# A change to a kernel

A Trainium2 kernel in raw Bass. Each change is traced through the code before it is run; then its result is given, and at the end why.

## The inputs

From the reference program:

~~~python
D_MODEL = 2048
BATCH = 1
SEQ = 256
DEPTH = 1
H_A = 8
DQK_A = 128
DV_A = 256
D_A = H_A * DV_A
QK_A = H_A * DQK_A
CHUNK = 64
CONV_K = 4
H_B = 16
D_NOPE = 128
D_ROPE = 64
D_HQK = D_NOPE + D_ROPE
D_VB = 128
D_B = H_B * D_VB
Q_LORA = 512
KV_LORA = 512
Q_BLOCK = 128
ROPE_THETA = 10000.0
EPS = 1e-6
NEG_INF = -1e30
SPLIT_SIZES = (QK_A, QK_A, D_A, D_A, H_A, H_A, D_A, Q_LORA, KV_LORA, D_ROPE, D_B, D_MODEL, D_MODEL)
N_IN = sum(SPLIT_SIZES)
MIX_WIDTH = D_MODEL
FOURIER_WIDTH = MIX_WIDTH // 2
N_FOURIER_GROUPS = 4
FOURIER_GROUP_DIM = FOURIER_WIDTH // N_FOURIER_GROUPS
ATTN_WIDTH = MIX_WIDTH - FOURIER_WIDTH
HEAD_DIM = 128
N_HEADS = ATTN_WIDTH // HEAD_DIM
WINDOW_DILATIONS = ((128, 1), (512, 4), (2048, 16))
D_FF = 4 * D_MODEL
IN_WIDTH = FOURIER_WIDTH + 3 * ATTN_WIDTH
RMS_EPS = 1e-6
_drawn_inputs = setup_inputs
def setup_inputs(seed=0):
    out = dict(first_inputs(seed))
    for name, value in second_inputs(seed + 1).items():
        if name != "x":
            out[name + "_2"] = value
    return out
def setup_inputs(seed=0):
    import zlib
    import numpy as np
    out = dict(_drawn_inputs(seed))
    spreads = {}
    factors = {'norm_g': 6.729,
     'mlstm_norm_g': 31.607,
     'q_lat_g': 8.0,
     'kv_lat_g': 8.0,
     'q_norm_g': 8.0,
     'k_norm_g': 8.0,
     'norm_mix_g_2': 19.491,
     'norm_mlp_g_2': 19.856,
     'norm_final_g_2': 7.493}
    for name, (base, spread) in spreads.items():
        noise = np.random.default_rng([zlib.crc32(name.encode()), seed]).standard_normal(out[name].shape)
        drawn = base * np.exp(spread * noise) if base else spread * noise
        out[name] = __import__('jax').numpy.asarray(drawn.astype(out[name].dtype))
    for name, factor in factors.items():
        out[name] = (out[name] * factor).astype(out[name].dtype)
    return out
~~~

## The kernel

This version passes the check below. Parts that the changes do not touch are left out, as marked.

~~~python
import concourse.bass as bass
from concourse import mybir
from contextlib import ExitStack, contextmanager
import numpy as np
P = 128
TOK, TT = 256, 2
D = 2048
KT = D // P
CW = 512
H_A, DK_A, DV_A = 8, 128, 256
H_B, D_NOPE, D_ROPE, D_HQK = 16, 128, 64, 192
H_2, HD_2 = 8, 128
# ... lines 13 to 18 left out
PIECE = 2 * CW
RING = 4
NORM_FULL = 8
NORM_LORA = 2
NORM_UP = 4
UP_W = 256
# ... lines 25 to 31 stand in the diff
UNITS_IN = 1 + 4 * 6
PAIRS_IN = 7
GROUPS_IN = (1, 4)
SUM_AT_IN = [(2, 5)] + [(3, 5)] * 4 + [(2, 5)] * 2
ORDER_IN = [(0, 2, 1, 3, 5, 4, 6, 7) if at[0] == 2 else (0, 2, 3, 1, 5, 4, 6, 7) for at in SUM_AT_IN]
def _sum_units():
    units = [UNITS_IN + STEPS * p + i for p in range(PAIRS_IN) for i in SUM_AT_IN[p]]
    first = [UNITS_MLP + 32 * (q // 2) + 16 + STEPS * (q % 2) for q in range(PAIRS)]
    return units + [f + i for f in first for i in SUM_AT]
SUM_UNITS = _sum_units()
SUMS_IN = 2 * PAIRS_IN
def _pieces():
    where, first = [], []
    for u in range(UNITS):
        first.append(len(where))
        if u in SUM_UNITS:
            where += [(u, 0, PIECE, False), (u, PIECE, CW, False), (u, 0, PIECE, True), (u, PIECE, PIECE, True)]
        else:
            where += [(u, 0, PIECE, False), (u, PIECE, PIECE, False)]
    return where, first
WHERE, FIRST_PIECE = _pieces()
PIECES = len(WHERE)
DEEP = FIRST_PIECE[UNITS_MLP]
# ... lines 55 to 65 left out
    at = 0
# ... lines 67 to 77 left out
def _latent_groups():
    put = {(c, j): [] for c in range(15) for j in range(8)}
    for c, name in enumerate(LATENT):
        kind, m = name[0], int(name[1])
        later = {"r": (4, 5), "k": (3, 4, 5), "q": (0, 1), "v": ()}[kind]
        for part, n in enumerate(later):
            put[c + 1 + n // 2, n % 2].append((kind, m, part))
    for g, at in enumerate(((8, 0), (9, 0), (13, 0), (13, 1), (14, 0), (14, 1), (14, 3), (14, 4))):
# ... lines 86 to 91 left out
        self.n, self.reg, self.step = 0, None, 0
    def add(self, k=1):
        self.n += k
    def at(self, ahead=0):
        v = self.n + ahead
        return v if self.reg is None else self.reg * self.step + v
# ... lines 98 to 110 left out
def build(nc, stream, x_in, consts_in, early_in, params_in, pos_in, dft_in, alibi_in, fg_in, wf_in, z_store, ga_store, gb_store,
# ... lines 112 to 114 left out
    MUL, ADD, SUB, MAX, MIN = ALU.mult, ALU.add, ALU.subtract, ALU.max, ALU.min
    ctx = ExitStack()
    with ctx:
        base = 16512
        K = 1024
        def place(name, shape, dt, kb):
            return nc.alloc_sbuf_tensor_at(name, shape, dt, offset=base + int(kb * K))
        raw = place("raw", [P, RING, 2 * PIECE], f32, 0)
        w_hi = place("w_hi", [P, RING, PIECE], f32r, 32)
        w_lo = place("w_lo", [P, RING, PIECE], f32r, 48)
        a_both = place("a_both", [P, KT, 2, TOK], f32r, 64)
        a_hi, a_lo = a_both[:, :, 0, :], a_both[:, :, 1, :]
        nat = place("nat", [P, TT, D], f32, 96)
# ... lines 128 to 131 left out
        z1 = place("z1", [P, TT, D], f32, 160.25)
        z2 = place("z2", [P, TT, D], f32, 176.25)
        scr = place("scr", [P, D], f32, 160.25)
        qn_t = place("qn_t", [P, H_B, TOK], f32, 112)
        kn_t = place("kn_t", [P, H_B, TOK], f32, 128)
        yb = place("yb", [P, TT, D], f32, 144.25)
        qr_t = place("qr_t", [P, H_B // 2, TOK], f32, 160.25)
        kr_t = place("kr_t", [P, H_B // 2, TOK], f32, 168.25)
        v_b = place("v_b", [P, TT, D], f32, 176.25)
# ... lines 141 to 143 left out
        w_sum_vo = place("w_sum_vo", [P, 2, 2 * PIECE], f32, 160.25)
        w_sum_z = place("w_sum_z", [P, 2, 2 * PIECE], f32, 176.25)
        x_whole = place("x_whole", [P, CW], f32, 188.25)
        xs = place("xs", [P, 4, P], f32, 190.25)
        ga = place("ga", [P, TT, D], f32, 112)
        gb = place("gb", [P, TT, D], f32, 128)
# ... lines 150 to 154 left out
        shared_of = [place(f"shared{m}", [P, TT, 4 * D_ROPE], f32, kb) for m, kb in enumerate((84, 86, 84, 86))]
# ... lines 156 to 168 left out
        v2 = place("v2", [P, TT, H_2 * HD_2], f32, 160.25)
        uf = place("uf", [P, TT, FG * FD], f32, 168.25)
        alibi = place("alibi", [P, H_2, 2 * TOK], f32, 176.25)
        m_hi = place("m_hi", [P, KT, TOK], f32r, 112)
        m_lo = place("m_lo", [P, KT, TOK], f32r, 128)
        w_hi_end = place("w_hi_end", [P, RING, PIECE], f32r, 64)
# ... lines 175 to 185 stand in the diff
        lo_places += [w_lo_end[:, i, :] for i in range(RING)]
        e_at = 180.25
        early = place("early", [P, N_EARLY], f32, e_at)
        mrow = place("mrow", [8, 2, P + TOK], f32, e_at + 2)
        sm = place("sm", [P, TT, 80], f32, e_at + 5)
        tmp = place("tmp", [P, TT, 32], f32, e_at + 6)
        f_nat = place("f_nat", [P, TT, 8], f32, e_at + 7)
        lf = place("lf", [P, TT, 8], f32, e_at + 7.25)
        at = 192.25
        cst = place("cst", [P, N_CONSTS], f32, at)
        at += N_CONSTS * 4 / K
        par = place("par", [P, N_PARAMS], f32, at)
        at += N_PARAMS * 4 / K
        at = -(-at * K // 32) * 32 / K
# ... lines 200 to 205 stand in the diff
        def little(name, shape, dt=f32):
            nonlocal at
            n = 1
            for s in shape[1:]:
                n *= s
# ... lines 211 to 249 left out
        inv3_sq = little("inv3_sq", [P, TT])
        inv3_neg = little("inv3_neg", [P, TT])
# ... lines 252 to 257 left out
        proj = [proj_all[:, i, :] for i in range(4)]
# ... lines 259 to 261 left out
        parts = (tbank + [bank_a, bank_b], proj)
# ... lines 263 to 272 left out
        def sem(name):
            return ctx.enter_context(nc.semaphore(name))
        raw_landed = [sem(f"raw_landed{i}") for i in range(RING)]
        w_rounded = sem("w_rounded")
        w_rest = sem("w_rest")
        w_used = sem("w_used")
# ... lines 279 to 290 left out
        dve_seq = sem("dve_seq")
# ... lines 292 to 352 left out
        m_rest = sem("m_rest")
        fg_in_s = sem("fg_in_s")
        weighted = sem("weighted")
        tile_done = sem("tile_done")
        w_summed = sem("w_summed")
        ms_summed = sem("ms_summed")
        ms_rounded = sem("ms_rounded")
        ms_rest = sem("ms_rest")
        part_done = sem("part_done")
# ... lines 362 to 367 stand in the diff
        GATED_IN = 2 + 8 + 8
        def wait(eng, s, value):
            if not isinstance(value, int) or value > 0:
                eng.wait_ge(s, value)
        x_v = x_in.rearrange("(t p) d -> p t d", p=P)
# ... lines 373 to 375 left out
        def _(sp):
            ident_cols = CONSTS["ident"]
            sp.dma_start(cst[:, ident_cols], consts_in[:, ident_cols]).then_inc(ident_ready, 16)
            for c in range(4):
# ... lines 380 to 382 left out
                sp.dma_start(nat[:, :, cols], x_v[:, :, cols]).then_inc(x_ready[c], 16)
# ... lines 384 to 388 left out
            for u in range(RING, UNITS):
                sp.wait_ge(w_rest, FIRST_PIECE[u - RING] + 2)
                sp.dma_start(raw[:, u % RING, :], stream[u]).then_inc(raw_landed[u % RING], 16)
            sp.wait_ge(out_ready, 2)
            sp.dma_start(out_v[:, 0, :], nat[:, 0, :]).then_inc(stored, 16)
            for n, c in ((3, 3), (4, 0)):
                cols = slice(c * CW, (c + 1) * CW)
                sp.wait_ge(out_ready, n)
                sp.dma_start(out_v[:, 1, cols], nat[:, 1, cols]).then_inc(stored, 16)
            sp.wait_ge(stored, 16 * 4)
        @block.gpsimd
        def _(pool):
# ... lines 401 to 426 left out
            for i, r in enumerate((slice(64, P), slice(0, 64))):
# ... lines 428 to 439 left out
            pool.wait_ge(w_used, RING + FIRST_PIECE[1 + 4 * 30 + 14])
# ... lines 441 to 446 left out
            pool.wait_ge(w_used, RING + FIRST_PIECE[1 + 4 * 30 + 14 + 4 * 8] + 1)
            pool.dma_start(yb[:, :, :], x_v).then_inc(x_again, 16)
            pool.wait_ge(gated, GATED_IN + 8)
            pool.dma_start(alibi[:, :, :], alibi_in).then_inc(alibi_in_s, 16)
            pool.dma_start(dft[:, :, :], dft_in).then_inc(dft_in_s, 16)
# ... lines 452 to 459 stand in the diff
        def _(pe):
            piece, chunk, tr = Tally(), Tally(), Tally()
            by_act, by_dve = Tally(), Tally()
            used = {by_act: t_by_act, by_dve: t_by_dve}
            readers = []
# ... lines 465 to 487 left out
            def project(hi, lo, k0=0, pieces=NORM_FULL, slot=None, before=None, free=None):
# ... lines 489 to 491 left out
                else:
                    wait(pe, proj_read, chunk.at(-1) * 2)
                for j in range(pieces):
                    if before:
                        before(j)
                    pe.wait_ge(w_rest, piece.at(1))
# ... lines 498 to 507 left out
                    last.then_inc(w_used, 1)
# ... lines 509 to 528 left out
            pe.sem_inc(w_used, RING)
# ... lines 530 to 541 left out
            for j in range(2):
                pe.wait_ge(t_by_dve, 4 * j + 4)
                pe.wait_ge(w_rest, piece.at(1))
# ... lines 545 to 552 left out
                last.then_inc(w_used, 1)
# ... lines 554 to 595 left out
            def plain_step(kt, whole, hi, lo, first=False):
                for h in range(2):
                    pe.wait_ge(w_rest, piece.at(1))
# ... lines 599 to 603 left out
                    last.then_inc(w_used, 1)
                    piece.add()
            def sum_step(kt, whole, mixed, hi, lo, s_hi, s_lo, rest, first, end):
                t0, t1 = slice(0, P), slice(P, TOK)
                a, b = kt, kt + 1
                pe.wait_ge(w_rest, piece.at(1))
                product(mixed[0], hi[:, a, t0], lo[:, a, t0], *weights(0, 0), first=first, end=end)
                product(whole[0], hi[:, b, t0], lo[:, b, t0], *weights(0, 1)).then_inc(w_used, 1)
                piece.add()
                pe.wait_ge(ms_rest, rest)
                pe.wait_ge(w_rest, piece.at(1))
                product(whole[1], s_hi[:, 3, :], s_lo[:, 3, :], *weights(0, 0)).then_inc(w_used, 1)
                piece.add()
                pe.wait_ge(w_rest, piece.at(1))
                product(mixed[1], s_hi[:, 1, :], s_lo[:, 1, :], *weights(0, 0), first=first, end=end)
                product(mixed[3], s_hi[:, 0, :], s_lo[:, 0, :], *weights(0, 1), first=first, end=end).then_inc(w_used, 1)
                piece.add()
                pe.wait_ge(w_rest, piece.at(1))
                product(mixed[2], s_hi[:, 2, :], s_lo[:, 2, :], *weights(0, 0), first=first, end=end)
                product(whole[2], hi[:, b, t1], lo[:, b, t1], *weights(0, 1)).then_inc(w_used, 1)
                piece.add()
            def end_step(kt, whole, hi, lo):
                pe.wait_ge(w_rest, piece.at(2))
                for o in END_ORDER:
# ... lines 628 to 630 left out
                    if o != END_ORDER[-1]:
                        last.then_inc(part_done, 1)
                last.then_inc(w_used, 2)
                piece.add(2)
            def pair_in(p):
                whole, mixed = parts_in[p % 2], parts_in[1 - p % 2]
                at = SUM_AT_IN[p]
                if p:
                    pe.wait_ge(part_read, 5 * (p - 1) + 1)
# ... lines 640 to 642 left out
                for step in range(STEPS):
                    kt = 2 * ORDER_IN[p][step]
                    if step == at[0]:
                        if p:
                            pe.wait_ge(part_read, 5 * p)
# ... lines 648 to 772 left out
            y_tail, y_head, y_before = turn(nat, lambda g: pe.wait_ge(gated, GATED_IN + 2 * (g // 2 + 1)))
            projection(b_head, b_before, y_tail)
            r_tail, r_head, r_before = turn(nat, lambda g: pe.wait_ge(res_ready, 2 * (g // 2 + 1)))
# ... lines 776 to 779 left out
            def scores_2(h):
                wait(pe, s_read, H_B + h)
# ... lines 782 to 791 left out
            def values_2(h, n):
                pe.wait_ge(t_by_act, n)
                wait(pe, o_read, H_B + h)
# ... lines 795 to 828 left out
            def channels_dft(g):
                pe.wait_ge(f_ge, g + 1)
                wait(pe, f_re, g)
# ... lines 832 to 841 left out
            def fourier_map(g):
                pe.wait_ge(f_re, g + 1)
                wait(pe, f_lo, g)
# ... lines 845 to 875 left out
            m_tail, m_head, m_before = turn(nat, lambda g: pe.wait_ge(res_ready, 8 + 2 * (g // 2 + 1)))
            projection(mix_slot, mix_before, m_tail)
            up = Tally()
            def project_up(slot=None, before=None):
                banks = [proj[2 * (chunk.n % 2) + f] for f in range(2)]
                wait(pe, proj_read, chunk.at(-1) * 2)
                together = 1 if before else 2
                for j in range(0, NORM_UP, together):
# ... lines 884 to 887 left out
                    for i in range(together):
                        pe.wait_ge(w_rest, piece.at(1 + i))
# ... lines 890 to 892 left out
                    for i in range(together):
# ... lines 894 to 896 left out
                        last.then_inc(w_used, 1)
# ... lines 898 to 901 left out
            def project_last():
                wait(pe, proj_read, chunk.at(-1) * 2)
                begin = piece.n
                for t in range(TT):
                    for j in range(NORM_FULL):
                        s = place_of(begin + j)
                        if t == 0:
                            pe.wait_ge(w_rest, piece.at(1))
                            piece.add()
                        for k in range(2):
                            kt, cols = 2 * j + k, slice(k * CW, (k + 1) * CW)
                            mh, ml = m_hi[:, kt, t * P:(t + 1) * P], m_lo[:, kt, t * P:(t + 1) * P]
# ... lines 914 to 920 left out
            def pair(q):
                whole, mixed = parts[q % 2], parts[1 - q % 2]
                if q:
                    pe.wait_ge(part_read, 5 * (PAIRS_IN + q - 1) + 1)
                else:
                    pe.wait_ge(t_by_dve, by_dve.at())
                for step in range(STEPS):
                    if q % 2 == 0:
                        pe.wait_ge(m_rest, up.at() - UP_CHUNKS + step + 1)
                    if step == SUM_AT[0]:
                        if q % 2 == 0:
                            pe.wait_ge(proj_read, chunk.at() * 2)
                        else:
# ... lines 934 to 940 stand in the diff
                    else:
                        plain_step(2 * step, whole, m_hi, m_lo, first=step == 0)
            sums = Tally()
            sums.add(len(GROUPS_IN))
            for n in range(N_SLABS):
                for c in range(UP_CHUNKS):
                    up.add()
                    if n and c < 2:
                        pe.wait_ge(part_read, 5 * (PAIRS_IN + 2 * n - 1) + (3, 5)[c])
# ... lines 950 to 956 left out
                else:
                    pe.wait_ge(part_read, 5 * (PAIRS_IN + PAIRS - 1) + 1)
                    project(m_hi, m_lo)
                    project_last()
                sums.add(len(SUM_AT))
            assert piece.n == PIECES, (piece.n, PIECES)
        @block.scalar
        def _(act):
            piece, done, chunk, tr, seq = Tally(), Tally(), Tally(), Tally(), Tally()
            sums = Tally()
            A = nc.scalar.activation
            def chain(ins):
                ins.then_inc(act_seq, 1)
                seq.add()
                act.wait_ge(act_seq, seq.at())
            def split(n=1):
                for _ in range(n):
# ... lines 974 to 976 left out
                    if piece.n == FIRST_PIECE[u]:
                        act.wait_ge(raw_landed[u % RING], (u // RING + 1 if piece.reg is None else piece.cycle(2 * RING)) * 16)
                    src = raw[:, u % RING, at:at + width]
                    if summed:
                        i = SUM_UNITS.index(u)
# ... lines 982 to 984 left out
                    if not (deep and piece.n >= PIECES - RING):
                        act.wait_ge(w_used, piece.at(RING + 1 - RING_DEEP if deep else 1))
                    s = place_of(piece.n) if piece.reg is None else piece.n % RING
                    A(hi_places[s][:, 0:width], src, ACT.Copy).then_inc(w_rounded, 1)
# ... lines 989 to 996 left out
            def banks():
                act.wait_ge(w_used, done.at(RING))
# ... lines 999 to 1015 left out
            def square_sum(junk, src, dst):
                wait(act, sumsq, sums.at())
# ... lines 1018 to 1029 left out
            A(stg2[:, 0, 0:TOK], banks()[0][:, 0:TOK], ACT.Copy).then_inc(proj_read, 2)
            def exp_slot(j):
# ... lines 1032 to 1035 left out
                if j == 7:
                    act.wait_ge(m_sum, 1)
                    A(expm[:, :, :], expm[:, :, :], ACT.Exp, scale=-1.0).then_inc(m_exp, 1)
# ... lines 1039 to 1052 left out
            def round_x_sums(i):
                act.wait_ge(ms_summed, i + 1)
                A(xs_hi[:, i, :, :], xs[:, :, :], ACT.Copy).then_inc(ms_rounded, 1)
# ... lines 1056 to 1065 left out
            def take_v(p, n):
                act.wait_ge(whole_added, 4 * (p + 1))
                for t in range(TT):
                    A(v_columns(t, 2 + n), joined[:, 2 * t + n, :].rearrange("p (h d) -> p h d", h=2), ACT.Copy,
                      scale=inv1[:, t:t + 1]).then_inc(proj_read, 1)
# ... lines 1071 to 1073 left out
            def take_o(p, n):
                act.wait_ge(whole_added, 4 * (p + 1))
                for t in range(TT):
                    if n == 0:
                        act.wait_ge(gated, tiles.at(2))
                        A(stg[:, t, :], joined[:, 2 * t, :], ACT.Sigmoid, scale=inv1[:, t:t + 1]).then_inc(proj_read, 1)
                    else:
                        A(stg2[:, t, :], joined[:, 2 * t + 1, :], ACT.Sigmoid, scale=inv1[:, t:t + 1]).then_inc(sig, 1)
                if n:
                    tiles.add(2)
            def take_z(p, n):
                act.wait_ge(whole_added, 4 * (p + 1))
                for t in range(TT):
                    act.wait_ge(gated, tiles.at(2))
                    A((stg, stg2)[n][:, t, :], joined[:, 2 * t + n, :], ACT.Sigmoid, scale=inv1[:, t:t + 1]).then_inc(sig, 1)
# ... lines 1089 to 1092 left out
            def pair_in(p):
                for step in range(STEPS):
                    def slot(j):
# ... lines 1096 to 1101 left out
                        if step == SUM_AT_IN[p][-1] + 1 and j == 0:
                            act.wait_ge(w_used, done.at(RING))
                            if p >= 5:
                                act.wait_ge(gated, tiles.at(2))
                            A(joined[:, 0, :], parts_in[1 - p % 2][0][:, :], ACT.Copy).then_inc(m_copied, 1)
                    pieces(4 if step in SUM_AT_IN[p] else 2, slot=slot)
                chunk.add(2)
            for i in range(2):
                pieces(slot=conv_slot if i == 0 else None)
                for t, b in enumerate(banks()):
                    A(v_columns(t, i), b[:, :].rearrange("p (h d) -> p h d", h=2), ACT.Copy,
                      scale=inv1[:, t:t + 1]).then_inc(proj_read, 1)
# ... lines 1114 to 1182 left out
            def place_key(h):
                if h < H_B:
                    act.wait_ge(t_by_act, copied.at())
                    r = slice(64 * (h % 2), 64 * (h % 2) + 64)
                    A(k_rot[h % 2][r, :], kr_t[r, h // 2, :], ACT.Copy).then_inc(k_rot_ready, 1)
            def heads_b(n):
                h, odd = divmod(n, 2)
                if not odd and h >= 0:
                    b = transposed()
                    wait(act, o_done, h - 1)
                    copied.add()
                    A(stg2[:, h % 2, 0:384], b[:, 0:384], ACT.Copy).then_inc(t_by_act, 1)
# ... lines 1195 to 1203 left out
            def squares(c):
# ... lines 1205 to 1208 left out
                wait(act, squared, before - 1)
                for t in range(TT):
                    A(squares_of[name][:, t, :], proj[t0 + t][:, :], ACT.Square,
                      scale=(inv_cq if name[0] in "rq" else inv_ckv)[:, t:t + 1]).then_inc(proj_read, 1)
            for c, name in enumerate(LATENT):
# ... lines 1214 to 1224 left out
                if name[0] == "v":
# ... lines 1226 to 1228 left out
                    A(v_b[:, 1, m * CW:(m + 1) * CW], banks()[1][:, :], ACT.Copy, scale=inv_ckv[:, 1:2]).then_inc(proj_read, 1)
# ... lines 1230 to 1237 left out
            for c in range(4):
# ... lines 1239 to 1245 left out
                for t, b in enumerate(banks()):
                    A(nat[:, t, c * CW:(c + 1) * CW], b[:, :], ACT.Copy).then_inc(proj_read, 1)
            act.wait_ge(g_in[0], 16)
            act.wait_ge(g_in[1], 16)
            for c in range(4):
                def slot(j, c=c):
# ... lines 1252 to 1255 left out
                    if j == 6:
                        act.wait_ge(gated, GATED_IN + 2 * c)
                        for t in range(TT):
                            A(stg[:, t, :], ga[:, t, c * CW:(c + 1) * CW], ACT.Sigmoid).then_inc(sig, 1)
                            A(stg2[:, t, :], gb[:, t, c * CW:(c + 1) * CW], ACT.Sigmoid).then_inc(sig, 1)
# ... lines 1261 to 1290 left out
            def heads_2(n):
                h, odd = divmod(n, 2)
                if not odd and h >= 0:
                    b = transposed()
                    wait(act, o_done, H_B + h - 1)
                    A(stg2[:, h % 2, :], b[:, :], ACT.Copy).then_inc(t_by_act, 1)
# ... lines 1297 to 1304 left out
            for i in range(2):
# ... lines 1306 to 1313 left out
                for t, b in enumerate(banks()):
                    A(v2[:, t, i * CW:(i + 1) * CW], b[:, :], ACT.Copy, scale=inv2[:, t:t + 1]).then_inc(proj_read, 1)
            for c in range(2):
# ... lines 1317 to 1321 left out
                if c:
                    slot(NORM_FULL - 1)
                    done.add(1)
                for t, b in enumerate(banks()):
                    A(uf[:, t, c * CW:(c + 1) * CW], b[:, :], ACT.Copy, scale=inv2[:, t:t + 1]).then_inc(proj_read, 1)
            split()
            high(a_hi, 4)
            def dft_out(g):
                wait(act, f_r, g - 1)
                act.wait_ge(f_g, g + 1)
                A(g_sb[:, g % 2, :, :].rearrange("p a b -> p (a b)"), proj[g][:, :], ACT.Copy, scale=1.0 / FD).then_inc(f_ge, 1)
            def mapped(g):
                act.wait_ge(f_y, g + 1)
                A(a_hi[:, 8 + 2 * g:10 + 2 * g, :], bank_b[:, :].rearrange("p (a b) -> p a b", a=2),
                  ACT.Copy).then_inc(f_hi, 1)
# ... lines 1337 to 1356 left out
                pieces(slot=slot)
                chunk.add()
            def round_hidden(c):
                act.wait_ge(up_squared, up.at(c + 1))
                A(m_hi[:, 2 * c:2 * c + 2, :].rearrange("p a b -> p (a b)"), stg2[:, c % 2, :],
# ... lines 1362 to 1368 stand in the diff
            def pair(q):
                for step in range(STEPS):
                    def slot(j):
                        if q % 2 == 0 and step == 0 and j == 0:
                            round_hidden(UP_CHUNKS - 1)
# ... lines 1374 to 1383 stand in the diff
            split(RING_DEEP - RING)
            for n in range(N_SLABS):
# ... lines 1386 to 1392 stand in the diff
                            round_sums(SUM_AT.index(c - 1))
                        if n == 0 and c == 0:
                            if j == 1:
                                turn_head(2, "mlp_g")
                                turn_head(3, "mlp_g")
# ... lines 1398 to 1400 left out
                    act.wait_ge(w_used, done.at(RING))
                    b = proj_all[:, 2 * (chunk.n % 2):2 * (chunk.n % 2) + 2, TOK:2 * TOK]
                    A(stg[:, c % 2, :].rearrange("p (f t) -> p f t", f=2), b, ACT.Copy).then_inc(crossed, 1)
                    chunk.add()
                pair(2 * n)
                if n < N_SLABS - 1:
                    pair(2 * n + 1)
                up.add(UP_CHUNKS)
# ... lines 1409 to 1415 stand in the diff
            pieces(slot=lambda j: res_squares(2, 18) if j == 3 else None)
            chunk.add()
            for t in range(TT):
                act.wait_ge(res_ready, 19 + t)
                square_sum(stg2[:, t, :], nat[:, t, 3 * CW:4 * CW], ss2[:, t, 3:4])
# ... lines 1421 to 1423 left out
            A(nat[:, 1, cols], nat[:, 1, cols], ACT.Copy, scale=inv4[:, 1:2]).then_inc(out_ready_act, 1)
            act.wait_ge(out_ready_act, 1)
            act.dma_start(out_v[:, 1, cols], nat[:, 1, cols]).then_inc(stored, 16)
        @block.vector
        def _(dve):
            piece, done, chunk, tr, seq, his = (Tally() for _ in range(6))
            V = nc.vector
            def chain(ins):
                ins.then_inc(dve_seq, 1)
                seq.add()
                dve.wait_ge(dve_seq, seq.at())
            def split(n=1):
                for _ in range(n):
# ... lines 1437 to 1441 left out
                    if summed:
                        src = w_sums(SUM_UNITS.index(u))[:, at:at + width]
                    dve.wait_ge(w_rounded, piece.at(1))
                    V.tensor_tensor(lo_places[s][:, 0:width], src, hi_places[s][:, 0:width].bitcast(f32),
                                    SUB).then_inc(w_rest, 1)
                    if u + 1 in SUM_UNITS and piece.n == FIRST_PIECE[u]:
                        sum_weights(u + 1)
                    piece.add()
            def sum_weights(u):
                i = SUM_UNITS.index(u)
# ... lines 1452 to 1454 left out
                if i > 1:
                    dve.wait_ge(w_rest, FIRST_PIECE[SUM_UNITS[i - 2]] + 4)
# ... lines 1457 to 1467 left out
            def banks():
                dve.wait_ge(w_used, done.at(RING))
# ... lines 1470 to 1536 left out
            def gates_slot(j):
# ... lines 1538 to 1546 left out
                if j == 1:
                    dve.wait_ge(gate_ln, 1)
                    V.scalar_tensor_tensor(lf[:, :, :], sm[:, :, 72:80], 0.0, lf[:, :, :], MIN, SUB).then_inc(lf_ready, 1)
                if j == 2:
                    dve.wait_ge(f_sum, 1)
                    chain(V.tensor_copy(f_nat[:, :, :], bank_a[:, 0:16].rearrange("p (t h) -> p t h", t=2)))
                    V.tensor_tensor(a_nat[:, :, :], sm[:, :, 64:72], f_nat[:, :, :], SUB).then_inc(a_ready, 1)
# ... lines 1554 to 1561 left out
                if j == 5:
# ... lines 1563 to 1566 left out
                    V.tensor_tensor(pick[:, :], cst[:, 0:8], cst[:, 32:40], ADD).then_inc(dve_seq, 1)
                    seq.add()
                    chain(V.tensor_copy(m_parts[0:8, :], m))
                    V.tensor_tensor(m_parts[32:40, :], m, m_parts[0:8, :].bitcast(f32), SUB).then_inc(m_row, 1)
# ... lines 1571 to 1577 left out
            def conv_slot(j, i):
                if j in (1, 3):
                    j //= 2
                    wait(dve, qk_ready, 2 * i)
# ... lines 1582 to 1584 left out
                    for n in range(4):
                        for f in range(2):
# ... lines 1587 to 1593 left out
                            if n < 3:
                                last.then_inc(dve_seq, 1)
                                seq.add()
                        if n < 3:
                            dve.wait_ge(dve_seq, seq.at())
# ... lines 1599 to 1656 left out
            def join_mixed(p, part):
                mixed, m = parts_in[1 - p % 2], joined
# ... lines 1659 to 1668 left out
            def join_whole(p):
                whole = parts_in[p % 2]
# ... lines 1671 to 1845 left out
            def heads_b(n):
                h, odd = divmod(n, 2)
                if not odd:
# ... lines 1849 to 1859 left out
                    V.tensor_reduce(nmax[:, h % 2, 0:1], s[:, 0:P], AX.X, MAX, negate=True).then_inc(dve_seq, 1)
# ... lines 1861 to 1893 left out
            for c in range(4):
                def slot(j, c=c):
# ... lines 1896 to 1899 left out
                    if j == 7:
                        for t in range(TT):
                            y = nat[:, t, c * CW:(c + 1) * CW]
                            dve.wait_ge(sig, 8 + 8 + 4 * c + 2 * t + 2)
                            V.tensor_tensor(y, y, stg[:, t, :], MUL).then_inc(dve_seq, 1)
                            seq.add()
                pieces(slot=slot)
                for t, b in enumerate(banks()):
                    y = nat[:, t, c * CW:(c + 1) * CW]
                    V.tensor_tensor(stg2[:, t, :], b[:, :], stg2[:, t, :], MUL).then_inc(proj_read, 1)
                    dve.wait_ge(proj_read, chunk.at(-1) * 2 + t + 1)
                    dve.wait_ge(dve_seq, seq.at())
                    V.tensor_tensor(y, y, stg2[:, t, :], ADD).then_inc(gated, 1)
# ... lines 1913 to 1968 left out
            def mapped(g):
                dve.wait_ge(f_hi, g + 1)
                k = slice(8 + 2 * g, 10 + 2 * g)
                V.tensor_tensor(a_lo[:, k, :], bank_b[:, :].rearrange("p (a b) -> p a b", a=2),
                                a_hi[:, k, :].bitcast(f32), SUB).then_inc(f_lo, 1)
            def real_part(g):
                dve.wait_ge(f_r, g + 1)
                wait(dve, f_y, g)
# ... lines 1977 to 1980 left out
                V.tensor_tensor(re_sb[:, :, 1:FD // 2], a, b, SUB)
# ... lines 1982 to 1995 left out
            for c in range(4):
                pieces(slot=last_maps if c == 0 else
                       (lambda j: turn_tail(j, "mlp_g")) if c == 3 else None)
                add_chunk(c, nat)
            def rest_of_hidden(c):
                dve.wait_ge(m_rounded, up.at(c + 1))
                V.tensor_tensor(m_lo[:, 2 * c:2 * c + 2, :].rearrange("p a b -> p (a b)"), stg2[:, c % 2, :],
                                m_hi[:, 2 * c:2 * c + 2, :].rearrange("p a b -> p (a b)").bitcast(f32),
                                SUB).then_inc(m_rest, 1)
            def sum_hidden(c):
                dve.wait_ge(up_squared, up.at(c + 1))
                wait(dve, ms_rest, ms_sums.at(SUM_AT.index(c)))
                m = stg2[:, c % 2, :].rearrange("p (b c) -> p b c", b=4)
                V.tensor_tensor(ms[:, 0, :], m[:, 0, :], m[:, 1, :], ADD)
                chain(V.tensor_tensor(ms[:, 1, :], m[:, 1, :], m[:, 3, :], SUB))
                chain(V.tensor_tensor(ms[:, 2, :], m[:, 3, :], ms[:, 0, :], SUB))
# ... lines 2012 to 2051 stand in the diff
                        if q % 2 == 0 and step == 0 and j == 1:
# ... lines 2053 to 2062 stand in the diff
                    o = nat[:, t, c * CW:(c + 1) * CW]
                    V.scalar_tensor_tensor(o, b[:, :], inv3_sq[:, t:t + 1], o, MUL, ADD).then_inc(res_ready, 1)
                    res.add()
                    dve.wait_ge(res_ready, res.at())
                    dve.sem_inc(proj_read, 1)
            def weigh(c):
                dve.wait_ge(fg_in_s, 16)
                dve.wait_ge(sumsq, 22 + 2 * (c + 1))
                y = nat[:, :, c * CW:(c + 1) * CW]
                V.tensor_tensor(y, y, fg[:, c * CW:(c + 1) * CW].unsqueeze(1).to_broadcast([P, TT, CW]),
                                MUL).then_inc(weighted, 1)
            up, ms_sums = Tally(), Tally()
            ms_sums.add(len(GROUPS_IN))
            split(RING_DEEP - RING)
            for n in range(N_SLABS):
                for c in range(UP_CHUNKS):
                    def slot(j):
                        if c and j == 2:
                            rest_of_hidden(c - 1)
                        if c - 1 in SUM_AT and j == 1:
                            sum_hidden(c - 1)
                        if c - 1 in SUM_AT and j == 3:
                            rest_of_sums(SUM_AT.index(c - 1))
# ... lines 2086 to 2090 left out
                        if n == 0 and c == 2 and j == 0:
                            dve.wait_ge(pow_done, 20)
                            chain(V.tensor_tensor(inv3_sq[:, :], inv3[:, :], inv3[:, :], MUL))
                            chain(V.tensor_scalar(inv3_neg[:, :], inv3_sq[:, :], -1.0, None, MUL))
                    pieces(NORM_UP, slot=slot)
                    dve.wait_ge(crossed, up.at(c + 1))
                    b = proj_all[:, 2 * (chunk.n % 2):2 * (chunk.n % 2) + 2, 0:TOK]
                    s = stg2[:, c % 2, :]
                    V.tensor_tensor(s.rearrange("p (f t) -> p f t", f=2), b,
                                    stg[:, c % 2, :].rearrange("p (f t) -> p f t", f=2), ADD).then_inc(proj_read, 2)
# ... lines 2101 to 2106 left out
                up.add(UP_CHUNKS)
                ms_sums.add(len(SUM_AT))
# ... lines 2109 to 2111 left out
            def last_chunk(t):
                dve.wait_ge(tile_done, t + 1)
                y = nat[:, t, 3 * CW:4 * CW]
                V.scalar_tensor_tensor(y, proj[2 * (chunk.n % 2) + t], inv3_sq[:, t:t + 1], y, MUL, ADD).then_inc(res_ready, 1)
# ... lines 2116 to 2121 left out
                V.scalar_tensor_tensor(y, y, inv4[:, t:t + 1], fg[:, 3 * CW:4 * CW], MUL, MUL).then_inc(out_ready, 1)
            last_chunk(0)
            dve.wait_ge(weighted, 3)
            V.tensor_scalar(nat[:, 0, 0:3 * CW], nat[:, 0, 0:3 * CW], inv4[:, 0:1], None, MUL).then_inc(out_ready, 1)
            last_chunk(1)
            V.tensor_scalar(nat[:, 1, 0:CW], nat[:, 1, 0:CW], inv4[:, 1:2], None, MUL).then_inc(out_ready, 1)
# ... lines 2128 to 2138 left out
    for step in range(STEPS):
# ... lines 2140 to 2143 left out
def _stream(i):
# ... lines 2145 to 2147 left out
    parts = []
# ... lines 2149 to 2158 left out
    for kind, part in (("q", uq[:, :, :D_NOPE]), ("r", uq[:, :, D_NOPE:]), ("k", ukv[:, :, :D_NOPE]),
                       ("v", ukv[:, :, D_NOPE:])):
# ... lines 2161 to 2238 left out
~~~

## The check

Each version is built for the chip and then run in the instruction-level simulator with its race detector on. The run must end, and the outputs must be finite and agree with the reference within bounds. A version can fail by a data race, a semaphore race, a deadlock, NaN or inf, wrong values, a read of memory that it has not written, or a refusal by the build. The simulator fills memory that was never written with NaN and refuses most reads of bytes that still belong to an earlier tile. The race detector takes semaphore waits and drains, with what follows from them, as order. Queue order serves between TensorE's matmuls and transposes, except in the row-tile case below; on another engine it does not order a compute instruction's write after an earlier compute instruction's read, whatever the distance. It also counts as data races, when nothing orders them, two engines on one PSUM bank and 32-partition quadrant, reads included; two matmuls from different row tiles of one tiling mode into one bank and quadrant; and two Pool instructions in which different Q7 cores both read or both write the same 16 partitions, the cores being counted from each operand's start partition. A wait on an engine's compute instruction covers its earlier compute instructions. Most reads of SBUF or PSUM bytes last written under another tensor's name are refused, padding included.

## Change 1, to the kernel above

~~~diff
--- before.py
+++ after.py
@@ -25,7 +25,7 @@
 UP_CHUNKS = D // UP_W
 UNITS = 1 + 4 * (4 + 4 + 8 + 4 + 2 + 8) + 14 + 4 * (4 + 4 + 4) + 4 * 8 + 4 * 4 + 4 * N_SLABS * 8
 STEPS = 8
-SUM_AT = (1, 2, 3)
+SUM_AT = (1, 2, 4, 5)
 PAIRS = 2 * N_SLABS - 1
 END_ORDER = (2, 3, 0, 1)
 UNITS_MLP = UNITS - N_SLABS * 32
@@ -175,11 +175,12 @@
         w_lo_end = place("w_lo_end", [P, RING, PIECE], f32r, 80)
         w_hi_deep = place("w_hi_deep", [P, 2, PIECE], f32r, 144.25)
         w_lo_deep = place("w_lo_deep", [P, 2, PIECE], f32r, 152.25)
-        ms_hi = place("ms_hi", [P, len(SUM_AT), 4, P], f32r, 160.25)
-        ms_lo = place("ms_lo", [P, len(SUM_AT), 4, P], f32r, 160.25 + 2 * len(SUM_AT))
-        ms = place("ms", [P, 4, P], f32, 160.25 + 4 * len(SUM_AT))
-        w_sum = place("w_sum", [P, 2, 2 * PIECE], f32, 162.25 + 4 * len(SUM_AT))
-        fg = place("fg", [P, D], f32, 162.25 + 4 * len(SUM_AT))
+        ms_at = [160.25 + 4 * i for i in range(3)] + [190.25]
+        ms_hi = [place(f"ms_hi{i}", [P, 4, P], f32r, ms_at[i]) for i in range(len(SUM_AT))]
+        ms_lo = [place(f"ms_lo{i}", [P, 4, P], f32r, ms_at[i] + 2) for i in range(len(SUM_AT))]
+        ms = place("ms", [P, 4, P], f32, 172.25)
+        w_sum = place("w_sum", [P, 2, 2 * PIECE], f32, 174.25)
+        fg = place("fg", [P, D], f32, 174.25)
         hi_places = [w_hi[:, i, :] for i in range(RING)] + [w_hi_deep[:, i, :] for i in range(2)]
         hi_places += [w_hi_end[:, i, :] for i in range(RING)]
         lo_places = [w_lo[:, i, :] for i in range(RING)] + [w_lo_deep[:, i, :] for i in range(2)]
@@ -200,6 +201,7 @@
         stg = place("stg", [P, TT, CW], f32, at)
         stg2 = place("stg2", [P, TT, CW], f32, at + 4)
         at += 8
+        drain = {2: stg2[:, 1, :], 3: stg[:, 0, :], 0: stg2[:, 0, :], 1: stg[:, 1, :]}
         x_of["k1"] = x_of["k3"] = stg
         squares_of = {"r0": stg2, "r1": sq_odd, "k0": stg2, "k1": sq_odd, "k2": stg2, "q0": sq_odd, "k3": stg2,
                       "q1": sq_odd, "q2": stg2, "q3": sq_last}
@@ -362,6 +364,10 @@
         part_read = sem("part_read")
         m_copied = sem("m_copied")
         whole_added = sem("whole_added")
+        mixed_scaled = sem("mixed_scaled")
+        mixed_in = sem("mixed_in")
+        mixed_added = sem("mixed_added")
+        whole_in = [sem(f"whole_in{o}") for o in range(4)]
         out_ready = sem("out_ready")
         out_ready_act = sem("out_ready_act")
         stored = sem("stored")
@@ -452,8 +458,20 @@
             pool.dma_start(wf[:, :, :, :], wf_in).then_inc(dft_in_s, 16)
             power(inv2[:, :], ms1[:, :], TT)
             power(inv3[:, :], ms1[:, :], TT)
-            pool.wait_ge(w_rest, FIRST_PIECE[SUM_UNITS[-1]] + 4)
-            pool.dma_start(fg[:, :], fg_in).then_inc(fg_in_s, 16)
+            for q in range(PAIRS):
+                if q == PAIRS - 1:
+                    pool.wait_ge(w_rest, FIRST_PIECE[SUM_UNITS[-1]] + 4)
+                    pool.dma_start(fg[:, :], fg_in).then_inc(fg_in_s, 16)
+                n1 = 2 * (q % 2)
+                out_of = lambda o: nat[:, o // 2, (n1 + o % 2) * CW:(n1 + o % 2 + 1) * CW]
+                pool.wait_ge(mixed_scaled, q + 1)
+                pool.dma_start(out_of(0), drain[0], accum_op=ADD).then_inc(mixed_in, 16)
+                pool.wait_ge(mixed_added, q + 1)
+                for i, o in enumerate(END_ORDER):
+                    pool.wait_ge(part_read, 5 * (PAIRS_IN + q) + 2 + i)
+                    if o == 0:
+                        pool.wait_ge(mixed_in, 16 * (q + 1))
+                    pool.dma_start(out_of(o), drain[o], accum_op=ADD).then_inc(whole_in[o], 16)
             for t in range(TT):
                 power(inv4[:, t:t + 1], ms1[:, t:t + 1], 1)
         @block.tensor
@@ -934,7 +952,7 @@
                             pe.wait_ge(part_read, 5 * (PAIRS_IN + q))
                     if step in SUM_AT:
                         i = SUM_AT.index(step)
-                        sum_step(2 * step, whole, mixed, m_hi, m_lo, ms_hi[:, i], ms_lo[:, i], sums.at(i + 1), i == 0,
+                        sum_step(2 * step, whole, mixed, m_hi, m_lo, ms_hi[i], ms_lo[i], sums.at(i + 1), i == 0,
                                  i == len(SUM_AT) - 1)
                     elif step == STEPS - 1:
                         end_step(2 * step, whole, m_hi, m_lo)
@@ -1362,7 +1380,21 @@
                   ACT.Copy).then_inc(m_rounded, 1)
             def round_sums(i):
                 act.wait_ge(ms_summed, ms_sums.at(i + 1))
-                A(ms_hi[:, i, :, :], ms[:, :, :], ACT.Copy).then_inc(ms_rounded, 1)
+                A(ms_hi[i][:, :, :], ms[:, :, :], ACT.Copy).then_inc(ms_rounded, 1)
+            def wait_drains(q):
+                for o in END_ORDER:
+                    act.wait_ge(whole_in[o], 16 * q)
+            def drain_whole(q):
+                for i, o in enumerate(END_ORDER):
+                    if i < 3:
+                        act.wait_ge(part_done, 3 * (PAIRS_IN + q) + i + 1)
+                    else:
+                        act.wait_ge(w_used, done.at(RING + 2))
+                    if o == 3:
+                        act.wait_ge(mixed_added, q + 1)
+                    if o == 0:
+                        act.wait_ge(mixed_in, 16 * (q + 1))
+                    A(drain[o], parts[q % 2][o][:, :], ACT.Copy, scale=inv3_sq[:, o // 2:o // 2 + 1]).then_inc(part_read, 1)
             def chunk_squares(c):
                 for t in range(TT):
                     square_sum(stg2[:, t, :], nat[:, t, c * CW:(c + 1) * CW], ss2[:, t, c:c + 1])
@@ -1374,10 +1406,15 @@
                         if step == SUM_AT[-1] + 1 and j == 0:
                             act.wait_ge(w_used, done.at(RING))
                             if q % 2:
-                                act.wait_ge(part_read, 5 * (PAIRS_IN + q - 1) + 1)
+                                wait_drains(q)
                             else:
                                 act.wait_ge(proj_read, chunk.at() * 2)
-                            A(stg[:, 0, :], parts[1 - q % 2][0][:, :], ACT.Copy).then_inc(m_copied, 1)
+                                act.wait_ge(m_rest, up.at(UP_CHUNKS))
+                            m = parts[1 - q % 2][0][:, :]
+                            A(drain[0], m, ACT.Copy, scale=inv3_sq[:, 0:1]).then_inc(mixed_scaled, 1)
+                            A(stg[:, 0, :], m, ACT.Copy).then_inc(m_copied, 1)
+                    if step == STEPS - 1:
+                        drain_whole(q)
                     pieces(4 if step in SUM_AT else 2, slot=slot)
             up, ms_sums = Tally(), Tally()
             ms_sums.add(len(GROUPS_IN))
@@ -1386,7 +1423,7 @@
                 for c in range(UP_CHUNKS):
                     def slot(j):
                         if n and c == 0 and j == 3:
-                            act.wait_ge(part_read, 5 * (PAIRS_IN + 2 * n))
+                            wait_drains(2 * n)
                         if c and j == 1:
                             round_hidden(c - 1)
                         if c - 1 in SUM_AT and j == 3:
@@ -1409,7 +1446,7 @@
                 ms_sums.add(len(SUM_AT))
             def slot(j):
                 if j in (3, 5):
-                    act.wait_ge(part_read, 5 * (PAIRS_IN + PAIRS))
+                    wait_drains(PAIRS)
                     chunk_squares((j - 3) // 2)
             pieces(slot=slot)
             chunk.add()
@@ -2012,40 +2049,31 @@
                 V.tensor_tensor(ms[:, 3, :], m[:, 2, :], ms[:, 2, :], ADD).then_inc(ms_summed, 1)
             def rest_of_sums(i):
                 dve.wait_ge(ms_rounded, ms_sums.at(i + 1))
-                V.tensor_tensor(ms_lo[:, i, :, :], ms[:, :, :], ms_hi[:, i, :, :].bitcast(f32), SUB).then_inc(ms_rest, 1)
+                V.tensor_tensor(ms_lo[i][:, :, :], ms[:, :, :], ms_hi[i][:, :, :].bitcast(f32), SUB).then_inc(ms_rest, 1)
             def add_mixed(q, part):
                 mixed, n1 = parts[1 - q % 2], 2 * (q % 2)
                 out = lambda t, n: nat[:, t, (n1 + n) * CW:(n1 + n + 1) * CW]
                 u, w = stg[:, 0, :], stg[:, 1, :]
                 if part == 0:
                     dve.wait_ge(w_used, done.at(RING))
-                    wait(dve, part_read, 5 * (PAIRS_IN + q))
                     dve.wait_ge(m_copied, PAIRS_IN + q + 1)
-                    V.scalar_tensor_tensor(out(0, 0), u, inv3_sq[:, 0:1], out(0, 0), MUL, ADD).then_inc(dve_seq, 1)
+                    if q % 2:
+                        dve.wait_ge(whole_in[1], 16 * q)
+                    if q > 1:
+                        for o in END_ORDER:
+                            dve.wait_ge(whole_in[o], 16 * (q - 1))
+                    chain(V.tensor_tensor(u, mixed[2][:, :], u, ADD))
+                    V.tensor_tensor(w, mixed[1][:, :], u, ADD).then_inc(dve_seq, 1)
                     seq.add()
-                    chain(V.tensor_tensor(u, mixed[2][:, :], u, ADD))
-                    chain(V.tensor_tensor(w, mixed[1][:, :], u, ADD))
-                if part == 1:
-                    chain(V.tensor_tensor(u, mixed[3][:, :], u, ADD))
-                    V.scalar_tensor_tensor(out(0, 1), w, inv3_neg[:, 0:1], out(0, 1), MUL, ADD).then_inc(dve_seq, 1)
+                else:
+                    dve.wait_ge(dve_seq, seq.at())
+                    V.tensor_tensor(u, mixed[3][:, :], u, ADD).then_inc(dve_seq, 1)
                     seq.add()
-                    chain(V.scalar_tensor_tensor(out(1, 0), u, inv3_neg[:, 1:2], out(1, 0), MUL, ADD))
-                if part == 2:
+                    chain(V.scalar_tensor_tensor(out(0, 1), w, inv3_neg[:, 0:1], out(0, 1), MUL, ADD))
                     V.tensor_tensor(w, mixed[1][:, :], u, ADD).then_inc(part_read, 1)
+                    V.scalar_tensor_tensor(out(1, 0), u, inv3_neg[:, 1:2], out(1, 0), MUL, ADD)
                     dve.wait_ge(part_read, 5 * (PAIRS_IN + q) + 1)
-                    V.scalar_tensor_tensor(out(1, 1), w, inv3_sq[:, 1:2], out(1, 1), MUL, ADD).then_inc(dve_seq, 1)
-                    seq.add()
-            def add_whole(q):
-                whole, n1 = parts[q % 2], 2 * (q % 2)
-                dve.wait_ge(dve_seq, seq.at())
-                for i, o in enumerate(END_ORDER):
-                    t, n = o // 2, o % 2
-                    if i < 3:
-                        dve.wait_ge(part_done, 3 * (PAIRS_IN + q) + i + 1)
-                    else:
-                        dve.wait_ge(w_used, done.at(RING + 2))
-                    y = nat[:, t, (n1 + n) * CW:(n1 + n + 1) * CW]
-                    V.scalar_tensor_tensor(y, whole[o][:, :], inv3_sq[:, t:t + 1], y, MUL, ADD).then_inc(part_read, 1)
+                    V.scalar_tensor_tensor(out(1, 1), w, inv3_sq[:, 1:2], out(1, 1), MUL, ADD).then_inc(mixed_added, 1)
             def pair(q):
                 for step in range(STEPS):
                     def slot(j):
@@ -2053,10 +2081,6 @@
                             rest_of_hidden(UP_CHUNKS - 1)
                         if step == SUM_AT[-1] + 1:
                             add_mixed(q, j)
-                        if step == SUM_AT[-1] + 2 and j == 0:
-                            add_mixed(q, 2)
-                    if step == STEPS - 1:
-                        add_whole(q)
                     pieces(4 if step in SUM_AT else 2, slot=slot)
             def add_scaled(c):
                 for t, b in enumerate(banks()):
~~~

### Trace

1. Hunks in order.
- `SUM_AT` goes from `(1, 2, 3)` to `(1, 2, 4, 5)`, so piece tables and sum units grow.
- `ms_hi`, `ms_lo` become lists at 160.25, 164.25, 168.25 and 190.25 KiB, `ms_lo` 2 KiB higher; `ms` is at 172.25, `w_sum` and `fg` at 174.25.
- `drain` maps outputs 0..3 to the halves of `stg2` and `stg`.
- New semaphores: `mixed_scaled`, `mixed_in`, `mixed_added`, `whole_in[4]`.
- Pool: a loop over pairs issues accumulating DMAs from `drain[o]` into `nat`.
- PE: list indexing only.
- ACT: `round_sums`, `wait_drains`, `drain_whole`, and a scaled copy of mixed[0]; three `part_read` waits become `wait_drains`.
- DVE: `add_mixed` has two parts, `add_whole` is removed.

2. Piece counts. A slab has 32 units: 16 up, then 8 and 8, for two pairs in every slab but the last. `_sum_units` adds each `SUM_AT` entry to the first unit of a pair, and `WHERE` follows it. ACT and DVE both use `4 if step in SUM_AT else 2`; PE takes 4 pieces in `sum_step` and 2 in its other steps. A pair has 4*4 + 4*2 = 24 pieces on each. `sum_weights(u + 1)` is called at the first piece of the unit before, for steps 0, 1, 3 and 4. `end` falls at i = 3, step 5, and the mixed banks are read from step 6. The counts agree.

3. Space. Each `ms_*` tile is 512 fp32 = 2048 bytes. The first three pairs end at 172.25, `ms` at 174.25, `w_sum` (16 KiB) at 190.25, `ms_hi[3]` at 192.25. `ms_lo[3]` takes 192.25 to 194.25, and `cst` starts at 192.25. Is anything there read later? `ms_lo[3]` is first written when c - 1 = 5. The visible `cst` columns serve the identity and the early gates; the last visible turns, with `"mlp_g"`, are at n = 0, c = 0. The sizes of `cst` and `par`, and the body of `power`, are left out. If the two together are under 2 KiB, `stg` would be hit as well. This stays an open risk and no finding.

4. Pool DMAs. The DMA goes SBUF to SBUF, fp32 to fp32, with accumulate, issued from Pool; the Trainium skill's DMA page ties per-element accumulate to that queue, so it is legal. The page also warns that nothing holds the destination bytes between read and write. For out_of(0) there are two accumulates in a pair: the second waits `mixed_in >= 16*(q+1)`. Output 1, 2 and 3 are changed by DVE first; Pool waits `mixed_added >= q+1`, which DVE raises on its last instruction, covering its earlier ones. Closed inside one pair.

5. Across pairs. Pair q and q-2 share the `nat` half. For q = 3, ACT does `wait_drains(3)` before `mixed_scaled`, covering pairs 0..2. DVE waits `whole_in[o] >= 16*(q-1)` = 32, covering pairs 0 and 1. For q = 2, the slab's c = 0 slot does `wait_drains(2)`. For q = 0, ACT waits `m_rest`, a DVE increment later than the residual writes. For the end, `wait_drains(PAIRS)` stands before `chunk_squares`. Closed.

6. Reuse of `stg`/`stg2`. For odd q, ACT writes `drain[0]` and `stg[:, 0]` after `wait_drains(q)`; DVE writes `u` after `m_copied`, and `w` = `stg[:, 1]` after `whole_in[1] >= 16*q`. For even q, the last reader of `stg2` is `rest_of_hidden`, covered by `m_rest >= up.at(UP_CHUNKS)`. At the next slab, ACT writes `stg` only after the j = 3 slot, and DVE writes `stg2` after `crossed`. ACT writes `drain[3]` (= `u`) after `mixed_added`, and `drain[1]` (= `w`) later on the same queue. `drain[0]` is rewritten after `mixed_in`. Closed.

7. Deadlock? ACT at step 7 waits for PE's end step. Its pieces were split up to `RING_DEEP` ahead, as the passing DVE relied on with `done.at(RING + 2)`. ACT waits on `mixed_added`; DVE raises it at step 6, j = 1, and needs from ACT `m_copied` (ACT step 6, j = 0) and splits that ACT issued before step 7. Pool needs `mixed_scaled`, from ACT at step 6. No cycle appears.

8. `part_read`. Before the change all five increments of a pair came from DVE: the mixed one, then four whole ones. Now the mixed one comes from DVE:
`V.tensor_tensor(w, mixed[1][:, :], u, ADD).then_inc(part_read, 1)`
and the four others from ACT:
`A(drain[o], ...).then_inc(part_read, 1)`.
Can ACT's first come ahead of DVE's? For i = 0, o = 2, ACT waits only `part_done >= 3*(PAIRS_IN+q)+1`. The `mixed_added` wait stands at o == 3, one later.

9. Does `part_done` carry DVE's mixed increment? PE's `end_step` waits `w_rest` for `piece.at(2)`. Number the step 6 pieces 0, 1 and the step 7 pieces 2, 3. The two extra deep places and `split(RING_DEEP - RING)` point to a lead of six, so pieces 2 and 3 are split at DVE's step 5, j = 0 and 1. Even with a lead of four they would be split in step 6, j = -2 and -1, which is still step 5. The mixed increment is in the slot of step 6, j = 1. PE waits for no `part_read` inside the end step, so this path gives no order.

10. Other paths from DVE to ACT. At step 6 ACT splits pieces up to 7, which are unsummed pieces of the next pair's step 1, so no fresh `w_summed` is needed. The raw ring for that unit waits on `w_rest` of step 5's second piece, earlier too. The visible `w_used` waits lead only to PE. The rest of ACT's `split` is partly left out, but its printed waits give nothing later than DVE's step 5.

11. Consequence, q = 0, with PAIRS_IN = 7. The count stands at 35. DVE does `dve.wait_ge(part_read, 36)` for its own write of `w`. Both DVE's increment and ACT's for output 2 can bring 36, unordered. If ACT's does, DVE reads `w` before its write is known complete. PE's wait before pair 1, `5 * (PAIRS_IN + q - 1) + 1` = 36, can likewise be met by ACT's, and pair 1's whole banks are pair 0's mixed banks, still being read by DVE. The same holds at every q that is followed by an odd pair, and DVE's wait at all of them.

12. Later thresholds: Pool's +2 comes after `mixed_added`, and the up chunks' +3 needs output 3, which is after `mixed_added`. Those are sound; only +1 is ambiguous.

13. Ranking. The unordered pair of increments on `part_read` exists in the code on every schedule, first at pair 0. The data race on `w` and on the mixed PSUM banks follows from it only where ACT wins. The `cst` overlay is unsettled. The forecast is a semaphore race on `part_read`, at DVE's or PE's wait for the first count of a pair.

Verdict before the run: it fails with a semaphore race (chance of passing: 14 in 100).

### Result

The version failed with a data race.

~~~text
PsumBankConflict: PSUM bank conflict (core 0): DVE READ(proj) and the earlier PE WRITE(proj) both use PSUM bank 1, partitions 0-31, and nothing orders them: the earlier instruction is PE instruction #6969 and engine DVE is only synchronized with PE instructions through #6927.
Prior Instruction I-9065 :  PE Matmult out=[dt.float32@proj_set+512:[[2048, 128], [1, 512]]] in=[dt.float32r@w_hi_50_set+2560:[[4096, 128], [1, 512]], dt.float32r@m_lo_107_set:[[4096, 128], [1, 128]]] start_tensor_calc=False stop_tensor_calc=False tile_size=(128, 128) tile_position=(0, 0) 
Current Instruction I-18137 : DVE TensorTensor wait:S[dve_seq]>=305 out=[dt.float32@stg_131_set+512:[[1024, 128], [1, 512]]] in=[dt.float32@proj_set+512:[[2048, 128], [1, 512]], dt.float32@stg_131_set:[[1024, 128], [1, 512]]] op=AluOpType.add  update:S[dve_seq]++1
~~~

## Trying a fix

Steps 8 and 11. Matmult I-9065, out at `proj_set+512`, is an odd pair's step 0; I-18137 is the even pair's `mixed[1]` read in `add_mixed` part 0. ACT's early `part_read` increment lets PE pass. ACT must wait for `mixed_added` before its first.

~~~diff
--- before.py
+++ after.py
@@ -1386,4 +1386,5 @@
                     act.wait_ge(whole_in[o], 16 * q)
             def drain_whole(q):
+                act.wait_ge(mixed_added, q + 1)
                 for i, o in enumerate(END_ORDER):
                     if i < 3:
@@ -1391,6 +1392,4 @@
                     else:
                         act.wait_ge(w_used, done.at(RING + 2))
-                    if o == 3:
-                        act.wait_ge(mixed_added, q + 1)
                     if o == 0:
                         act.wait_ge(mixed_in, 16 * (q + 1))
~~~

`mixed_added` follows DVE's `part_read` increment and its wait for it, so ACT's four increments come after both, and PE's first count must be DVE's. DVE needs only `m_copied`, older drains and splits that ACT likely issued before step 7, so no cycle appears. The remaining risk is a fault hidden so far: the overlay of `ms_lo[3]` on `cst`, or an unseen use of `stg2` or `nat` beside a drain. Chance of passing: 77 in 100.

The patched version passed the check.

By the printed waits the first count is now DVE's, also at PE's wait before the last projections, and the passing run agrees; the patched version was not run on a chip. It cures the fault but over-orders: "must wait for `mixed_added`" is false, since DVE's `part_read` increment suffices. Output 2's drain gives up overlap with DVE's last mixed add. "DVE needs only" is false: it also waits for PE's `w_used`. The splits were a guess at left-out lines.

## Why change 1 failed

A threshold on a shared counter protects a PSUM bank only when it cannot be met before the bank's last read is done. That follows from a wait counting increments without their source. Before the change DVE alone raised `part_read` in these pairs, with its mixed increment first in each. The change gave ACT the other four, and ACT's first does not wait for DVE's mixed reads. On a chip the overwrite can lose the mixed sum, and the Trainium skill's PSUM page says that simultaneous access to one bank and quadrant raises an error and corrupts reads (not run).

The trace in hindsight. Steps 8 to 11 reached the cause, including the PE wait that ACT can meet and pair 1's reuse of the mixed banks. Step 11's list left out PE's wait for the first count of the last pair, before the last projections. Step 13 went wrong: it forecast "a semaphore race on `part_read`" and not the bank race, without counting how far PE can run once ACT's increment comes first.

Step 9's own numbering would have shown it. With step 6 as pieces 0 and 1, the next pair's step 0 holds pieces 4 and 5. At the lead of six likely there, these are split at DVE slots -2 and -1, before `add_mixed` starts. So PE can finish the end step, pass the +1 wait and write `proj` while DVE still stands before part 0. The exposed reads therefore include part 0, ahead of DVE's own `part_read` wait in part 1, on which step 11 put its first weight.

The overlay of `ms_lo[3]` on `cst`, left open in step 3, stands in the patched version too and did not fail there.

To carry over. When increments of a shared counter move to a second engine, check each threshold for which increments can meet it. If the wait guards a PSUM bank's reuse, follow the released engine to its first write there and forecast the bank conflict when that write can precede the old reader.
